# A change to a kernel

A Trainium2 kernel in raw Bass. Each change is traced through the code before it is run; then its result is given, and at the end why.

## The inputs

From the reference program:

~~~python
D_MODEL = 2048
BATCH = 1
SEQ = 256
DEPTH = 2
DEC_BATCH = 1
DEC_SEQ = 32
PAST_LEN = 256
CHUNK = 64
N_MIXERS = 2
N_LRU_LAYERS = (DEPTH + 1) // 2
N_POOL_LAYERS = DEPTH // 2
D_RNN = D_MODEL
LRU_HEADS = 8
LRU_BLOCK = D_RNN // LRU_HEADS
CONV_WIDTH = 4
LRU_C = 8.0
POOL_WINDOWS = (2, 4, 8, 16)
POOL_GROUPS = 4
POOL_GROUP_DIM = D_MODEL // POOL_GROUPS
POOL_STATE = max(POOL_WINDOWS) - 1
MOE_GROUPS = 4
MOE_EXPERTS_PER_GROUP = 4
N_EXPERTS = MOE_GROUPS * MOE_EXPERTS_PER_GROUP
MOE_TOP_K = 2
D_EXPERT = 512
DEEPNORM_ALPHA = (2.0 * DEPTH) ** 0.25
DEEPNORM_BETA = (8.0 * DEPTH) ** -0.25
LN_EPS = 1e-5
kernel_name = "hawk_pool_hmoe_stream_step"
F32 = jnp.float32
~~~

The reference program's inputs, by name, type and shape:

~~~text
x_prompt: float32 [1, 256, 2048]
x_sample: float32 [1, 32, 2048]
state_lru_h: float32 [1, 1, 2048]
state_lru_conv: float32 [1, 1, 3, 2048]
state_pool: float32 [1, 1, 15, 2048]
lru_w_in: float32 [1, 2048, 4096]
lru_conv_w: float32 [1, 4, 2048]
lru_conv_b: float32 [1, 2048]
lru_w_a: float32 [1, 8, 256, 256]
lru_b_a: float32 [1, 8, 256]
lru_w_x: float32 [1, 8, 256, 256]
lru_b_x: float32 [1, 8, 256]
lru_lambda: float32 [1, 2048]
lru_w_out: float32 [1, 2048, 2048]
pool_w: float32 [1, 4, 512, 512]
pool_scale: float32 [1, 2048]
ln_g: float32 [2, 2, 2048]
ln_b: float32 [2, 2, 2048]
moe_router_g_w: float32 [2, 2048, 4]
moe_router_g_b: float32 [2, 4]
moe_router_e_w: float32 [2, 2048, 16]
moe_router_e_b: float32 [2, 16]
moe_w_gate_up: float32 [2, 16, 2048, 1024]
moe_w_down: float32 [2, 16, 512, 2048]
~~~

## The kernel

This version passes the check below. Parts that the changes do not touch are left out, as marked.

~~~python
import numpy as np
import concourse.bass as bass
from concourse import mybir
from contextlib import ExitStack
F32 = mybir.dt.float32
F32R = mybir.dt.float32r
I32 = mybir.dt.int32
ALU = mybir.AluOpType
ACT = mybir.ActivationFunctionType
AX = mybir.AxisListType
D = 2048
KD = D // 128
TP, TS = 256, 32
T = TP + TS
TILES = [(0, 128), (128, 128), (256, 32)]
HEADS = 8
CW = 4
TG = TP + TS + CW - 1
SEAM = TP + CW - 2
UX = TG + CW - 1
NG, NE = 4, 4
FE = 512
KF = FE // 128
W = 96
ES = 64
MORE = (T - 1) // ES
# ... lines 27 to 30 left out
PT = TS + PW
# ... lines 32 to 41 left out
NPART, PART = 4, 1024
# ... lines 43 to 50 left out
WINDOW_POS = {we: sum(CHUNKS_OF[k] for k, _ in WINDOW_ORDER[:i]) for i, we in enumerate(WINDOW_ORDER)}
WINDOW_PARTS = [(kind, e, q) for kind, e in WINDOW_ORDER for q in range(CHUNKS_OF[kind] * PARTS_CHUNK)]
GU_END = [(WINDOW_POS["gu", e] + CHUNKS_OF["gu"]) * PARTS_CHUNK for e in range(NE)]
PAIRS = KD // 2
SLOT_GT_AT = PARTS_CHUNK * 4
TURN_ACT_AT = {GU_END[0] + 6: 0, **{GU_END[e] + 4: e for e in range(1, NE)}}
NEXT_AT = {GU_END[NE - 1] + 6 + q: q for q in range(PAIRS)}
# ... lines 58 to 63 stand in the diff
IN_BANK = (4, 5, 6, 7, 0, 1, 4, 5)
TAIL_BANK = 6
BACK_BANK = (0, 1, 5, 6, 7, 2, 3, 4)
QB = 32
# ... lines 68 to 72 left out
TGP = TG + 1
def ring_no(base, p, first):
    return base + p if first and p < NSLOT else base + p - 1
# ... lines 76 to 85 left out
class SelfOrder:
    def __init__(self, eng, sem):
        self.eng, self.sem, self.n, self.i, self.per = eng, sem, 0, None, 0
    def start(self, i, per):
        self.i, self.per, self.n = i, per, 0
    def __call__(self, ins):
        self.n += 1
        ins.then_inc(self.sem, 1)
        self.eng.wait_ge(self.sem, self.n if self.i is None else self.i * self.per + self.n)
    def also(self, ins):
        self.n += 1
        ins.then_inc(self.sem, 1)
    def check(self):
        assert self.n == self.per, (self.n, self.per)
def encoder_step(nc, A, O):
    ctx = ExitStack()
    with ctx:
        def sb(name, shape, dt=F32):
            return ctx.enter_context(nc.sbuf_tensor(name, shape, dt))
        def sem(name):
            return ctx.enter_context(nc.semaphore(name))
        with nc.sbuf_tensor("ring_lo", [128, NSLOT, SLOT], F32R) as ring_lo:
# ... lines 108 to 111 left out
        with nc.sbuf_tensor("ylo", [128, KD, T], F32R) as ylo:
            pass
        with nc.sbuf_tensor("gate_hi", [128, 3 * D], F32R) as gate_hi:
            pass
        xtok = sb("xtok", [128, 3, D])
        with nc.sbuf_tensor("uc_split", [128, 12 * TGP], F32R) as uc_split:
            pass
        arena = sb("arena", [128, 12 * TGP])
        prmT = sb("prmT", [128, 24 * KD])
# ... lines 121 to 125 left out
        ones = sb("ones", [128, 128])
# ... lines 127 to 129 left out
        before = sb("before", [128, 128])
        iota_i = sb("iota_i", [128, 128], I32)
        iota_f = sb("iota_f", [128, 128])
        tok_i = sb("tok_i", [128, 3], I32)
        vals = sb("vals", [128, 3, NV])
        tok, rank_vals, gate_vals = vals[:, :, 0:2], vals[:, :, 2:2 + NE], vals[:, :, 2 + NE:NV]
# ... lines 136 to 157 left out
        r4 = [sb(f"r4_{i}", [128, 3, 4]) for i in range(5)]
# ... lines 159 to 172 left out
        src_now = sb("src_now", [128, 1], I32)
# ... lines 174 to 181 left out
        ps = ctx.enter_context(nc.psum_tensor("ps", [128, 8, 512], F32))
        def carve(tensor, at, *shape):
            n = int(np.prod(shape))
            v = tensor[:, at:at + n]
            names = " ".join("abc"[:len(shape)])
            kw = {"abc"[i]: s for i, s in enumerate(shape[1:], 1)}
            return v.rearrange(f"p ({names}) -> p {names}", **kw) if len(shape) > 1 else v
        with nc.sbuf_tensor("work", [128, NPART * PART], F32) as work:
            pass
        whi = sb("whi", [128, NPART, PART], F32R)
        with nc.sbuf_tensor("xsel", [128, KD * NE * ES], F32) as xsel_f:
            pass
        operands = sb("operands", [128, KD * T], F32R)
        yhi = carve(operands, 0, KD, T)
        xsel = carve(xsel_f, 0, KD, NE * ES)
        up = carve(work, 0, FE)
        act = carve(work, FE, 2, KF * W)
        sel = carve(work, 1280, NE, ES)
        spread_to = carve(work, 1536, NE, W)
        slot_iota = carve(work, 1920, WINS * W)
        slot_gate = carve(work, 2688, WINS * NE)
        slot_rank = carve(work, 2720, (WINS + 1) * NE)
        slot_tok = carve(work, 2756, WINS, 2)
        slot_f = carve(work, 2772, 2, WINS)
        members = carve(work, 2788, 3, NG + NG * NE)
        rslot = carve(work, 2848, NE)
        last_block = carve(work, 3584, 512)
        Gh = members[:, :, 0:NG]
        best, second, masked = [carve(arena, 2816 + i * 60, 15, 4) for i in range(3)]
        top, runner, first_at = [carve(arena, 2996 + i * 15, 15) for i in range(3)]
# ... lines 212 to 222 stand in the diff
        prow_out = arena[0:PT, 0:D]
        UC, GG, GS, TR, TX, AA = [carve(arena, i * 2 * TGP, 2, TGP)[:, :, 0:TG] for i in range(6)]
        UC_all = carve(arena, 0, 2, TGP)
        UC_lo, UC_hi = [carve(uc_split, i * 2 * TGP, 2, TGP) for i in (3, 5)]
        gates_hi = gate_hi[:, KD * T:KD * T + 1024]
        TL = carve(sqm, 0, 2, TG)
        sq_last = [sqm[:, 0:T], sqm[:, T:2 * T], uext[:, 0, 0:T], uext[:, 1, 0:T]]
# ... lines 230 to 236 stand in the diff
        x_in = [sem(f"x_in{i}") for i in range(3)]
        prm_in, wr_in, pst_in, brow_in = sem("prm_in"), sem("wr_in"), sem("pst_in"), sem("brow_in")
        consts = sem("consts")
# ... lines 240 to 249 left out
        tr_act = {i: sem(f"tr_act{i}") for i in (0, 1, 2)}
# ... lines 251 to 265 left out
        sums_copied = sem("sums_copied")
        stat_done = {i: sem(f"stat_done{i}") for i in (0, 2)}
        var_ready = {i: sem(f"var_ready{i}") for i in (0, 2)}
        std_ready = {i: sem(f"std_ready{i}") for i in (0, 2)}
# ... lines 270 to 275 stand in the diff
        lg_done = sem("lg_done")
        ex_in = sem("ex_in")
        ex_out = sem("ex_out")
        oh_ready = sem("oh_ready")
# ... lines 280 to 287 left out
        x_out = [sem(f"x_out{i}") for i in two]
# ... lines 289 to 294 left out
        rows_turned = [sem(f"rows_turned{i}") for i in two]
# ... lines 296 to 321 left out
        x_rows = [nc.dram_tensor(f"x_rows{l}", (T, D), F32).ap() for l in two]
        n_rows = nc.dram_tensor("n_rows", (T, D), F32).ap()
# ... lines 324 to 334 left out
        def _(eng):
            xp, xs = A["x_prompt"][0], A["x_sample"][0]
            for i, (t0, m) in enumerate(TILES):
                src = xp[t0:t0 + m, :] if t0 < TP else xs
                eng.dma_start(xtok[0:m, i, :], src).then_inc(x_in[i], 16)
            def rows(v, src):
# ... lines 341 to 357 left out
            for h in range(HEADS):
                for j in range(3):
# ... lines 360 to 363 left out
                    if n == 0:
                        for q in range(PARTS_CHUNK):
                            eng.dma_start(dst[:, q * PART:(q + 1) * PART].rearrange("p (k c) -> p k c", c=256),
                                          w_in[:, 4 * q:4 * q + 4, D:D + 256]).then_inc(first_in[q], 16)
                            if q == 0:
                                norm_rows()
                    elif j < 2:
                        col = h * 256 + (D if j == 0 else 0)
# ... lines 372 to 375 left out
                    else:
                        for a, w in enumerate((w_a, w_x)):
# ... lines 378 to 392 left out
            def window_loads(l, group, seq, base, first=False):
# ... lines 394 to 396 left out
                for kind, e in WINDOW_ORDER:
                    for c in range(CHUNKS_OF[kind]):
                        w, per_expert = (gu_w[l], D * 2 * FE) if kind == "gu" else (dn_w[l], FE * D)
                        at = snap(group * (NE * per_expert) + (e * per_expert + c * 128 * SLOT))
# ... lines 401 to 406 stand in the diff
                        if first and l == 1 and NSLOT - NG <= p < NSLOT:
                            eng.wait_ge(chunks_done, HEADS + (p - 1))
                        else:
                            if first and NSLOT < p <= 2 * NSLOT:
                                held = p - NSLOT - 1
                            else:
                                held = p - NSLOT + (NG if first and l == 1 and p < NSLOT else 0)
                            eng.wait_ge(parts_used, snap(seq * PARTS_WIN + parts_before(l, held + 1)))
                        n = ring_no(base, p, first)
# ... lines 416 to 418 left out
            for l, base in enumerate((C_MOE0, C_MOE1)):
# ... lines 420 to 426 left out
                window_loads(l, 0, extra, base, first=True)
# ... lines 428 to 431 left out
                with eng.If(n_win > NG):
                    with eng.Fori(NG, n_win) as w:
                        g = eng.value_load(route_i[0:1, l, bass.ds(w - (NG - 1), 1)], min_val=0, max_val=NG - 1)
# ... lines 435 to 437 left out
                if l == 0:
# ... lines 439 to 443 left out
                    for c, landed in ((slice(0, D // 2), back_in), (slice(D // 2, D), back_late)):
                        for dst, (t0, m) in zip((xtok[:, 0, c], xtok[:, 2, c], xtok[W:128, 1, c]), TILES):
                            eng.dma_start(dst, n_rows[t0:t0 + m, c]).then_inc(landed, 16)
        @block.gpsimd
        def _(eng):
            eng.memset(ident[:, :], 0.0).then_inc(consts, 1)
            eng.memset(before[:, :], 1.0).then_inc(consts, 1)
            eng.memset(ones[:, :], 1.0).then_inc(consts, 1)
            eng.memset(share[:, :], 1.0 / (32 * D)).then_inc(consts, 1)
# ... lines 453 to 457 left out
            eng.iota(iota_i[:, :], pattern=[[1, 128]], base=0, channel_multiplier=0).then_inc(consts, 1)
            eng.iota(tok_i[:, :], pattern=[[128, 3]], base=0, channel_multiplier=1).then_inc(consts, 1)
            def moe(l):
# ... lines 461 to 467 stand in the diff
                        eng.wait_ge(rows_last[l], 1)
                    else:
                        eng.wait_ge(x_out[l], 48)
                        eng.wait_ge(dst_ready[l], turn)
                        eng.wait_ge(rows_ready[l], turn)
                    if l == 0:
                        eng.indirect_dma_start(n_rows, bass.IndirectOffsetOnAxis(dst_now[0:W, 0:1], 0), ZS, None,
                                               bounds_check=T - 1, oob_is_err=False)\
                           .then_inc(rows_out[l], 16)
                    else:
                        eng.indirect_dma_start(O["y_prompt"][0], bass.IndirectOffsetOnAxis(dst_now[0:W, 0:1], 0), ZS, None,
                                               bounds_check=TP - 1, oob_is_err=False).then_inc(rows_out[l], 16)
                        eng.indirect_dma_start(O["y_sample"][0], bass.IndirectOffsetOnAxis(dst_now[0:W, 1:2], 0), ZS, None,
                                               bounds_check=TS - 1, oob_is_err=False).then_inc(rows_out[l], 16)
                def window(turn, first=False):
                    if not first:
                        put(turn)
                    eng.wait_ge(x_out[l], 48)
# ... lines 486 to 506 left out
        def _(eng):
            for l in two:
                eng.dma_start(arena[l * KD:(l + 1) * KD, 0:512],
                              A["moe_router_g_w"][l].rearrange("(k p) g -> k (p g)", p=128)).then_inc(wr_in, 16)
                eng.dma_start(arena[l * KD:(l + 1) * KD, 512:2560],
# ... lines 512 to 515 left out
            def rows(v, src):
                r0, q = (v % 8) * KD, v // 8
                eng.dma_start(prow[r0:r0 + src.shape[0], q, :], src).then_inc(prm_in, 16)
            rows(V_CW, A["lru_conv_w"].rearrange("l w (b p) -> (l w b) p", p=128))
            rows(V_CB, A["lru_conv_b"].rearrange("l (b p) -> (l b) p", p=128))
            rows(V_BA, A["lru_b_a"].rearrange("l h (b p) -> (l h b) p", p=128))
            rows(V_BX, A["lru_b_x"].rearrange("l h (b p) -> (l h b) p", p=128))
            rows(V_LAM, A["lru_lambda"].rearrange("l (b p) -> (l b) p", p=128))
            def turn_in(n):
                q, t0 = n % 4, TILES[n // 4][0]
                eng.wait_ge(tr_full[0], n + 1)
                eng.activation(xT[:, 4 * q:4 * q + 4, t0:t0 + 128],
                               ps[:, IN_BANK[n], :].rearrange("p (k c) -> p k c", k=4), ACT.Copy).then_inc(tr_act[0], 1)
            def evacuate_rows(which, part):
                for n in part:
# ... lines 531 to 537 stand in the diff
            turn_in(4)
            def high_part(p):
                n, at = ((p // PARTS_HEAD) * 3 + (p % PARTS_HEAD) // PARTS_CHUNK if p < PARTS_LRU else
                         C_OUT + (p - PARTS_LRU) // PARTS_CHUNK), p % PARTS_CHUNK
# ... lines 542 to 550 left out
            eng.wait_ge(tr_act[0], 3)
# ... lines 552 to 554 left out
            eng.activation(xT[:, :, TP:T], ps[:, TAIL_BANK, :].rearrange("p (k c) -> p k c", k=KD), ACT.Copy)\
               .then_inc(tr_act[0], 1)
            eng.wait_ge(tr_act[0], 4)
# ... lines 558 to 562 left out
            eng.wait_ge(tr_act[0], 5)
# ... lines 564 to 576 left out
            eng.activation(prmT[:, 0:336], ps[:, 5, 0:336], ACT.Copy).then_inc(init_cp, 1)
# ... lines 578 to 581 left out
            for h in range(HEADS):
                if h == 1:
                    for l in two:
                        for a, name in enumerate(("ln_g", "ln_b")):
                            eng.dma_start(affine_of[:, l, a, :].rearrange("p (c j) -> p c j", c=4),
                                          A[name][l, 0].rearrange("(c p j) -> p c j", c=4, j=4)).then_inc(brow_in, 16)
                    for t0, m in TILES:
                        eng.dma_start(n_rows[t0:t0 + m, :].rearrange("t (a c) -> t a c", c=256),
                                      place[0:m, 0:256].unsqueeze(1).to_broadcast([m, D // 256, 256])).then_inc(back_in, 16)
# ... lines 591 to 617 left out
                for b in range(2):
                    blk = h * 2 + b
                    eng.activation(TR[:, b, :], ps[:, 4 + b, 0:TG], ACT.Tanh, scale=0.5,
                                   bias=half_ba[:, bass.ds(blk, 1)])
                    last = eng.activation(TX[:, b, :], ps[:, 6 + b, 0:TG], ACT.Tanh, scale=0.5,
                                          bias=half_bx[:, bass.ds(blk, 1)])
                last.then_inc(ri_read, 1)
                eng.wait_ge(ri_read, h + 2)
                for b in range(2):
                    blk = h * 2 + b
                    c = c_lam[:, bass.ds(blk, 1)]
# ... lines 629 to 655 left out
            def moe(l):
                if l == 0:
                    eng.wait_ge(brow_in, 128)
                eng.wait_ge(cols_ready, l + 1)
                def rows(i):
# ... lines 661 to 667 stand in the diff
                eng.wait_ge(ex_in, 2 * l + 1)
                eng.activation(r4[1][:, :, :], r4[0][:, :, :], ACT.Exp).then_inc(ex_out, 1)
                eng.wait_ge(ex_in, 2 * l + 2)
                eng.activation(r1[3][:, :, :], r1[2][:, :, :], ACT.Exp).then_inc(ex_out, 1)
                if l == 0:
# ... lines 673 to 677 left out
                    for j, o in enumerate(dst):
                        eng.dma_start(o.rearrange("(b p) -> b p", p=128), cstT[j:128:8, :]).then_inc(out_st, 16)
                eng.wait_ge(x_out[l], 48)
                eng.wait_ge(rows_in[l], 16)
                if l == 0:
                    for dst, name in zip(res_row[0], ("ln_g", "ln_b")):
                        eng.dma_start(dst, A[name][0, 0:1, :].to_broadcast([W, D])).then_inc(ln_row_in, 16)
                if l == 1:
                    for i, name in enumerate(("ln_g", "ln_b")):
                        eng.dma_start(ln_row[i], A[name][1, 1:2, :].to_broadcast([W, D])).then_inc(ln_row_in, 16)
                base = C_MOE0 if l == 0 else C_MOE1
                def even_rows(w, q):
                    eng.wait_ge(rows_turned[l], w * PAIRS + (q + 1))
                    for b in range(2):
                        k = 2 * q + b
                        last = eng.activation(xsel[:, k, :], ps[:, 6, b * 256:(b + 1) * 256], ACT.Identity,
                                              scale=affine_of[:, l, 0, k:k + 1], bias=affine_of[:, l, 1, k:k + 1])
                    last.then_inc(xsel_even[l], 1)
                def take_last(used):
                    for r, c in enumerate(LAST_OF_BANK):
# ... lines 698 to 703 left out
                def normalise(done, done_sem):
                    if l == 0:
                        eng.wait_ge(znorm_ready[l], done)
                        eng.activation(ZS, ZS, ACT.Identity, scale=zr[0:W, :], bias=zn[0:W, :]).then_inc(done_sem, 1)
                def window(w, first=False, own=False, ahead=False):
                    seq = w if l == 0 else w + act_extra[0]
                    parts0 = parts_base(l) + NPART
                    if not first:
# ... lines 712 to 723 left out
                    for e in range(NE):
                        eng.wait_ge(parts_used, seq * PARTS_WIN + (parts0 + GU_END[e]))
                        eng.activation(th[0:ES, :], ps[0:ES, e % 2, :], ACT.Tanh, scale=0.5)
                        eng.activation(up[0:ES, :], ps[ES:2 * ES, e % 2, :], ACT.Copy).then_inc(th_ready[l], 1)
                        eng.wait_ge(act_turned[l], w * (NE + 1) + (e + 2))
                        eng.activation(act[:, e % 2, :], ps[:, 6 + e % 2, 0:KF * W], ACT.Copy).then_inc(act_ready[l], 1)
                        if e == 0 and first and l == 1:
                            eng.wait_ge(slots_full, 3 * l + 3)
                            eng.dma_start(res_row[1][0], A["ln_g"][1, 0:1, :].to_broadcast([W, D])).then_inc(ln_row_in, 16)
                            eng.wait_ge(parts_used, seq * PARTS_WIN + (parts0 + (NSLOT + 1) * PARTS_CHUNK))
                            eng.dma_start(res_row[1][1], A["ln_b"][1, 0:1, :].to_broadcast([W, D])).then_inc(ln_row_in, 16)
# ... lines 735 to 748 left out
                if l == 0:
# ... lines 750 to 755 left out
                    for k in range(0, KD, 2):
                        eng.wait_ge(back_turned, k + 1)
                        g, b = (V_LNG + 1) * KD + k, (V_LNB + 1) * KD + k
                        eng.activation(xT[:, k, :], ps[:, BACK_BANK[k % 8], 0:T], ACT.Identity, scale=prmT[:, g:g + 1],
                                       bias=prmT[:, b:b + 1]).then_inc(x_ready[1], 1)
# ... lines 761 to 771 left out
            eng.dma_start(O["pool_sample"][0, 0], prow_out[TS:PT, :]).then_inc(out_st, 16)
# ... lines 773 to 777 left out
        def _(eng):
            mm = nc.tensor.matmul
# ... lines 780 to 787 left out
            def rows_of_x(which):
                for n in range(12):
                    i, q = n // 4, n % 4
                    t0, m = TILES[i]
                    if n == 4:
                        eng.wait_ge(cols_ready, which)
                    elif n >= 6:
                        eng.wait_ge(tr_act[which], n - 5)
# ... lines 796 to 810 left out
            eng.wait_ge(tr_act[0], 1)
# ... lines 812 to 815 left out
            eng.wait_ge(tr_act[0], 2)
# ... lines 817 to 887 left out
            def sum_blocks(n, r):
                for bank, ready, src in ((7, z_ready[n], [z[:, 4 * r + j, :] for j in range(4)]),
                                         (6, sq_ready[n], sq_of[n][4 * r:4 * r + 4])):
                    eng.wait_ge(ready, 4 * r + 4)
                    for j in range(4):
                        last = mm(ps[32 * j:32 * (j + 1), bank, 0:T], share[:, :], src[j], start=(r == 0),
# ... lines 894 to 900 left out
                for j in range(4):
                    at = (n // 2) * 20 * KD + 4 * r + j
                    last = mm(ps[32 * j:32 * (j + 1), 5, 0:T], wr_all[:, at:at + 31 * KD + 1:KD], z[:, 4 * r + j, :],
# ... lines 904 to 906 left out
            def total(n):
                eng.wait_ge(sums_copied, n + 2)
                for a, partial in enumerate((mean, msq)):
                    for i in range(3):
                        last = mm(ps[:, 7, 3 * a + i:3 * a + i + 1], partial[:, i * 128:(i + 1) * 128], ones[:, 0:1],
                                  start=True, stop=True)
                last.then_inc(stat_done[n], 1)
            for i in range(N_OUT):
# ... lines 915 to 917 left out
                if i == 1:
                    eng.wait_ge(router_ready, 1)
                    for l in two:
                        for a in range(2):
                            last = mm(ps[:, 5, 32 + (2 * l + a) * 20:32 + (2 * l + a + 1) * 20],
                                      scol[:, l, a:a + 1].to_broadcast([20, 128]), ident[0:20, 0:20], start=True, stop=True)
# ... lines 924 to 926 left out
                for q in range(PARTS_CHUNK):
# ... lines 928 to 933 left out
                    for k in range(4 * q, 4 * q + 4):
                        for b in range(2):
                            at = (k % 4) * 256 + b * 128
                            hi, lo = whi[:, part % NPART, at:at + 128], lo_at(n, q)[:, at:at + 128]
                            o = ps[:, (2 * i + b) % 4, 0:T]
                            mm(o, hi, yhi[:, k, :], start=(k == 0), stop=False)
                            mm(o, hi, ylo[:, k, :], start=False, stop=False)
                            last = mm(o, lo, yhi[:, k, :], start=False, stop=(k == KD - 1))
# ... lines 942 to 948 stand in the diff
                    last = mm(ps[0:m, 6, i * 32:i * 32 + 20], lgT[:, t0:t0 + m], fold[:, :], start=True, stop=True)
                last.then_inc(lg_done, 1)
                rows_of_x(1 + l)
                eng.wait_ge(oh_ready, 2 * l + 1)
                m = NG + NG * NE
                for i in range(3):
                    for j in range(i + 1):
                        last = mm(ps[:, 4, i * m:(i + 1) * m], (before if j == i else ones)[:, :], members[:, j, :],
# ... lines 957 to 963 left out
                def slots(at, wins, m, c0):
                    for w in wins:
                        for i in range(3):
# ... lines 967 to 990 stand in the diff
                        for e in range(NE):
                            last = nc.tensor.transpose(ps[0:ES, 7, e * W:(e + 1) * W], sel[0:W, e, :], ident[0:W, 0:W])
                        last.then_inc(act_turned[l], 1)
                    def turn_act(e):
                        eng.wait_ge(gated[l], w * NE + (e + 1))
                        eng.wait_ge(act_ready[l], w * (NE + 1) + 1)
                        for f in range(KF):
                            last = mm(ps[:, 6 + e % 2, f * W:(f + 1) * W], th[0:ES, :].rearrange("s (c p j) -> s c j p", c=2, j=2)[:, f // 2, f % 2, :],
                                      spread_to[0:ES, e, :], start=True, stop=True)
                        last.then_inc(act_turned[l], 1)
                    for i, (kind, e, q) in enumerate(WINDOW_PARTS):
                        p = i // PARTS_CHUNK
                        n, in_spare = ring_no(base, p, first), first and p == NSLOT
                        held = spare if in_spare else ring_at(n)
                        if first and i == FIRST_GATES_AT:
                            eng.wait_ge(gate_ready, l + 1)
                            slots(16, range(1), NE, 2 + NE)
                        if first and i == OVER_AT:
                            eng.wait_ge(oh_ready, 2 * l + 2)
                            for a in range(3):
                                for j in range(a + 1):
                                    mm(ps[:, 4, a * NG:(a + 1) * NG], (before if j == a else ones)[:, :],
                                       r4[4][:, j, :], start=(j == 0), stop=(j == a))
                            for j in range(3):
                                last = mm(ps[:, 4, 3 * NG:4 * NG], ones[:, :], r4[4][:, j, :],
                                          start=(j == 0), stop=(j == 2))
                            last.then_inc(cnt_done, 1)
                        if first and i == PLACES_AT:
# ... lines 1019 to 1021 left out
                            turn_spread()
                        if i in TURN_ACT_AT:
                            turn_act(TURN_ACT_AT[i])
                        if (own or first) and i in OWN_AT:
# ... lines 1026 to 1032 stand in the diff
                                eng.wait_ge(act_ready[l], w * (NE + 1) + (4 + r))
                            select_rows(w + 1, r)
                        if i % PARTS_CHUNK == 0:
                            if in_spare:
# ... lines 1037 to 1042 left out
                        if kind == "gu":
# ... lines 1044 to 1046 left out
                            for half in range(2):
                                last = mm(ps[half * ES:(half + 1) * ES, e % 2, :], xsel[:, k, e * ES:(e + 1) * ES],
                                          wt[:, half * 512:(half + 1) * 512], start=(k == 0), stop=(k == KD - 1),
                                          tile_position=(0, half * ES))
                        else:
# ... lines 1052 to 1054 left out
                            if e == 0 and q == 0:
                                if first:
# ... lines 1057 to 1063 left out
                            for r, f in products:
                                wt = held[:, (f % 2) * D:(f % 2 + 1) * D]
                                start, stop = e == 0 and f == 0, e == NE - 1 and f == KF - 1
                                c = LAST_OF_BANK[r]
                                for rows, slots0, d in ((0, 0, r), (QB, QB, r), (2 * QB, 2 * QB, r), (3 * QB, c * QB, 3)):
                                    last = mm(ps[rows:rows + QB, 2 + r, :], act[:, e % 2, f * W + slots0:f * W + slots0 + QB],
                                              wt[:, d * 512:(d + 1) * 512], start=start, stop=stop, tile_position=(0, rows))
                        last.then_inc(parts_used, 1)
                for w in range(FLAT):
                    window(w, first=w == 0, ahead=w < FLAT - 1)
# ... lines 1074 to 1077 left out
                if l == 0:
# ... lines 1079 to 1089 left out
                    for k in range(KD):
# ... lines 1091 to 1099 left out
                        zk, bank = xtok[:, 1, k * 128:(k + 1) * 128], BACK_BANK[k % 8]
                        mm(ps[:, bank, 0:TP], zk, place[:, 0:TP], start=False, stop=False)
                        mm(ps[:, bank, TP:T], zk, place[:, TP:T], start=False, stop=True).then_inc(back_turned, 1)
# ... lines 1103 to 1109 left out
            for g in range(NG):
# ... lines 1111 to 1120 left out
                for b in range(4):
                    if g >= 1:
                        eng.wait_ge(z_ready[2], 4 * (g - 1) + b + 1)
                    for k in range(4):
                        last = mm(ps[:, b, 0:T], wv[:, k, b * 128:(b + 1) * 128], pdiff[g % 2][:, k, :],
# ... lines 1126 to 1133 left out
        def _(eng):
            V = nc.vector
            link = SelfOrder(eng, vself)
            TS_, TT_, STT = V.tensor_scalar, V.tensor_tensor, V.scalar_tensor_tensor
            marks = []
            def signal(s, n=1):
                marks.append(0)
                c = len(marks)
                V.memset(mark[0:1, c:c + 1], 0.0).then_inc(s, n)
            V.memset(tiny[:, :], 1e-30)
            V.memset(uext[:, :, :], 0.0)
            V.memset(place[:, :], 0.0)
            V.memset(mean[:, :], 0.0)
            V.memset(wr_all[:, 40 * KD:], 0.0)
            V.memset(msq[:, :], 0.0)
            V.memset(valid[:, 0:2, :], 1.0)
            link(V.memset(valid[:, 2, :], 0.0))
            link(V.memset(valid[0:32, 2, :], 1.0))
            eng.wait_ge(consts, 8)
            link(V.tensor_copy(iota_f[:, :], iota_i[:, :]))
            V.memset(src_now[:, :], 1 << 20)
# ... lines 1155 to 1157 left out
            V.tensor_copy(gidx[:, :], iota_f[:, 0:4])
# ... lines 1159 to 1161 left out
            TS_(firstw[:, :], iota_f[:, 0:4], -1.0, 4.0, ALU.mult, ALU.add)
            link(TS_(rcount[:, :], iota_f[:, 0:16], 1.0, None, ALU.add))
# ... lines 1164 to 1177 left out
            for n in (1, 3, 5, 7):
                q, t0 = n % 4, TILES[n // 4][0]
                eng.wait_ge(tr_full[0], n + 1)
                V.tensor_copy(xT[:, 4 * q:4 * q + 4, t0:t0 + 128],
# ... lines 1182 to 1188 left out
            def low_of_x(k0, k1, t0, t1):
                for a, b in ((k0, min(k1, XLO_SPLIT)), (max(k0, XLO_SPLIT), k1)):
                    if a < b:
                        at = 1024 + (a % XLO_SPLIT) * T
                        slot = (SLOT0 + 2) % NSLOT if a < XLO_SPLIT else (SLOT0 + 5) % NSLOT
                        o = ring_lo[:, slot, at:at + (b - a) * T].rearrange("p (k t) -> p k t", t=T)[:, :, t0:t1]
                        ins = TT_(o, xT[:, a:b, t0:t1], yhi[:, a:b, t0:t1].bitcast(F32), ALU.subtract)
                return ins
            for q in range(4):
                eng.wait_ge(xs_hi, q + 1)
                ins = low_of_x(4 * q, 4 * q + 4, 0, TP)
                ins.then_inc(xs_lo, 1)
                low_part(q)
                if q == 0:
                    eng.wait_ge(xs_tail_hi, 1)
                    ins = low_of_x(0, KD, TP, T)
                    ins.then_inc(xs_tail_lo, 1)
# ... lines 1206 to 1238 left out
            for h in range(HEADS):
# ... lines 1240 to 1260 left out
                V.tensor_copy(cst[:, bass.ds(h * 2, 2), 3:6], uext[:, :, UX - 3:UX]).then_inc(uext_free, 1)
# ... lines 1262 to 1318 left out
            for part in range(NPART, PARTS_OUT):
# ... lines 1320 to 1322 left out
                if part == NPART + 1:
                    keep_state(HEADS - 1)
                    for l in two:
                        gain = prmT[:, (V_LNG + 2 * l) * KD:(V_LNG + 2 * l + 1) * KD]
                        ins = TT_(wrT[:, l, :, :], wrT[:, l, :, :], gain.unsqueeze(1).to_broadcast([128, 20, KD]), ALU.mult)
# ... lines 1328 to 1334 left out
            def layer_norm(n):
# ... lines 1336 to 1352 left out
                for i in range(3):
                    ins = STT(shift_of[:, i, :], srow[:, l, 0, :], tnmr[:, i:i + 1], srow[:, l, 1, :], ALU.mult, ALU.add)
                link(ins)
                eng.wait_ge(lg_done, l + 1)
                for i, (t0, m) in enumerate(TILES):
                    ins = STT(logit[0:m, i, :], ps[0:m, 6, i * 32:i * 32 + 20], trstd[0:m, i:i + 1], shift_of[0:m, i, :],
                              ALU.mult, ALU.add)
                link(ins)
            def bc(v, n):
                return v.to_broadcast([128, 3, n])
# ... lines 1363 to 1368 left out
            def moe(l):
# ... lines 1370 to 1374 left out
                TT_(r4[0][:, :, :], lg, tops[:, :, 0:1].to_broadcast([128, 3, 4]), ALU.subtract).then_inc(ex_in, 1)
# ... lines 1376 to 1379 left out
                for i in range(3):
                    ins = TT_(members[:, i, NG:].rearrange("p (g j) -> p g j", g=4),
                              Gh[:, i, :].unsqueeze(2).to_broadcast([128, 4, 4]), masked[:, 5 * i + 1:5 * i + 5, :], ALU.mult)
                ins.then_inc(oh_ready, 1)
                gw, over_g = r4[2], r4[4]
                pos, most, over, fit, both_fit, at_slot = r1[0], r1[1], r1[4], r1[8], r1[7], r1[6]
# ... lines 1386 to 1390 left out
                V.tensor_reduce(r1[2][:, :, 0], r4[3][:, :, :], AX.X, ALU.add).then_inc(ex_in, 1)
# ... lines 1392 to 1402 left out
                def settle():
# ... lines 1404 to 1406 left out
                    TT_(over_g[:, :, :], Gh, bc(over[:, :, :], 4), ALU.mult).then_inc(oh_ready, 1)
# ... lines 1408 to 1413 left out
                def overflow():
                    eng.wait_ge(cnt_done, 2 * l + 2)
                    block, first, slot = r1[1], r1[7], r1[0]
# ... lines 1417 to 1440 left out
                def one_hot(w0, w1):
                    for i in range(3):
                        iota = iota_f[:, 0:W] if w1 == 1 else slot_iota[:, w0 * W:w1 * W]
                        if w1 == 1:
                            ins = TS_(P[:, i, 0:W], iota, at_slot[:, i, :], fit[:, i, :], ALU.is_equal, ALU.mult)
                        else:
                            ins = TS_(P[:, i, w0 * W:w1 * W], iota, slotno[:, i, :], None, ALU.is_equal)
                    ins.then_inc(P_ready, 1)
# ... lines 1449 to 1489 left out
                def fetch_from(w):
                    V.tensor_copy(src_now[0:W, :], slot_src[0:W, bass.ds(w, 1)]).then_inc(src_ready[l], 1)
                def put_to(done):
                    for i in range(1 + l):
                        ins = V.tensor_copy(dst_now[0:W, i:i + 1], slot_dst[0:W, i, bass.ds(done - 1, 1)])
                    ins.then_inc(dst_ready[l], 1)
                def odd_rows(w, q):
                    eng.wait_ge(rows_turned[l], w * PAIRS + (q + 1))
                    for b in range(2):
                        k = 2 * q + b
                        ins = TS_(xsel[:, k, :], ps[:, 7, b * 256:(b + 1) * 256], affine_of[:, l, 0, k:k + 1],
                                  affine_of[:, l, 1, k:k + 1], ALU.mult, ALU.add)
                    ins.then_inc(xsel_odd[l], 1)
                def choose(lk, ranks):
                    lk(TS_(rslot[0:W, :], ranks, -1.0, None, ALU.add))
                    TT_(sel[0:W, :, :], iota_f[0:W, 0:ES].unsqueeze(1).to_broadcast([W, NE, ES]),
                        rslot[0:W, :].unsqueeze(2).to_broadcast([W, NE, ES]), ALU.is_equal).then_inc(sel_ready[l], 1)
# ... lines 1507 to 1511 left out
                def row_stats(done, b):
                    eng.wait_ge(z_done[l], done * 4 + (b + 1))
                    V.bn_stats(zstat[0:W, b, :], ZS[:, b * 512:(b + 1) * 512]).then_inc(vrow[l], 1)
# ... lines 1515 to 1526 left out
                def row_affine(h):
                    c = slice(h * 1024, (h + 1) * 1024)
                    STT(ZS[:, c], ZS[:, c], zmv[0:W, 0:1], ln_row[0][:, c], ALU.subtract, ALU.mult).then_inc(vaff[l], 1)
                def row_finish(done, h, done_sem):
                    c = slice(h * 1024, (h + 1) * 1024)
                    eng.wait_ge(vaff[l], done * 2 + (h + 1))
                    ins = STT(ZS[:, c], ZS[:, c], zr[0:W, :], ln_row[1][:, c], ALU.mult, ALU.add)
                    if h == 1:
                        ins.then_inc(done_sem, 1)
                def window(w, first=False, own=False, ahead=False):
# ... lines 1537 to 1551 left out
                    if first:
                        overflow()
                        if l == 0:
                            for a in range(WINS):
                                ins = TS_(slot_iota[:, a * W:(a + 1) * W], iota_f[:, 0:W], float(a * W), None, ALU.add)
# ... lines 1557 to 1575 left out
                    for e in range(NE):
                        eng.wait_ge(th_ready[l], w * NE + (e + 1))
                        lk(STT(th[0:ES, :], th[0:ES, :], 1.0, ps[0:ES, e % 2, :], ALU.add, ALU.mult))
                        TT_(th[0:ES, :], th[0:ES, :], up[0:ES, :], ALU.mult).then_inc(gated[l], 1)
                        if e == 0:
                            if first:
# ... lines 1582 to 1593 left out
                        if e == 1:
                            eng.wait_ge(ln_row_in, 32 + 64 * l)
                            if first:
# ... lines 1597 to 1599 left out
                            lk(STT(ZS, XS, ALPHA, res_row[l][0], ALU.mult, ALU.mult))
                            STT(ZS, res_row[l][1], ALPHA, ZS, ALU.mult, ALU.add).then_inc(kept[l], 1)
                        if e == 0:
                            eng.wait_ge(act_turned[l], w * (NE + 1) + 1)
                            choose(lk, slot_rank[0:W, bass.ds((w + 1) * NE, NE)])
                    if ahead:
                        for q in range(1, PAIRS, 2):
# ... lines 1607 to 1612 stand in the diff
                TT_(src_now[0:W, :], zn[0:W, :], ps[0:W, 5, 0:1], ALU.add).then_inc(src_ready[l], 1)
                choose(link, ps[0:W, 5, 2:2 + NE])
                gates()
                for q in range(1, PAIRS, 2):
                    odd_rows(0, q)
                for w in range(FLAT):
                    window(w, first=w == 0, ahead=w < FLAT - 1)
# ... lines 1620 to 1625 left out
                if l == 0:
# ... lines 1627 to 1629 left out
                    for t0, m in TILES:
                        TS_(place[0:W, t0:t0 + m], iota_f[0:W, 0:m], float(t0), slot_f[0:W, 0, bass.ds(n_win - 1, 1)],
                            ALU.add, ALU.is_equal)
# ... lines 1633 to 1646 left out
                else:
                    eng.wait_ge(znorm_ready[0], n_win)
                    for q in range(2, 4):
                        c = slice(q * 512, (q + 1) * 512)
                        TS_(ZS[:, c], ZS[:, c], zr[0:W, :], zn[0:W, :], ALU.mult, ALU.add).then_inc(z_done[0], 1)
                    dve_extra.append(eng.snap(n_win - NG))
            def pool_add(g):
# ... lines 1654 to 1656 left out
                for b in range(4):
                    k = 4 * g + b
                    c = V_SCALE * KD + k
                    STT(z[:, k, :], ps[:, b, 0:T], prmT[:, c:c + 1], z[:, k, :], ALU.mult, ALU.add)\
# ... lines 1661 to 1689 left out
            for k in range(1, KD, 2):
                eng.wait_ge(back_turned, k + 1)
                g, b = (V_LNG + 1) * KD + k, (V_LNB + 1) * KD + k
                TS_(xT[:, k, :], ps[:, BACK_BANK[k % 8], 0:T], prmT[:, g:g + 1], prmT[:, b:b + 1], ALU.mult, ALU.add).then_inc(x_odd, 1)
# ... lines 1694 to 1721 left out
~~~

## The check

Each version is built for the chip and then run in the instruction-level simulator with its race detector on. The run must end, and the outputs must be finite and agree with the reference within bounds. A version can fail by a data race, a semaphore race, a deadlock, NaN or inf, wrong values, a read of memory that it has not written, or a refusal by the build. The simulator fills memory that was never written with NaN and refuses most reads of bytes that still belong to an earlier tile. The race detector takes semaphore waits and drains, with what follows from them, as order. Queue order serves between TensorE's matmuls and transposes, except in the row-tile case below; on another engine it does not order a compute instruction's write after an earlier compute instruction's read, whatever the distance. It also counts as data races, when nothing orders them, two engines on one PSUM bank and 32-partition quadrant, reads included; two matmuls from different row tiles of one tiling mode into one bank and quadrant; and two Pool instructions in which different Q7 cores both read or both write the same 16 partitions, the cores being counted from each operand's start partition. A wait on an engine's compute instruction covers its earlier compute instructions. Most reads of SBUF or PSUM bytes last written under another tensor's name are refused, padding included.

## Change 1, to the kernel above

~~~diff
--- before.py
+++ after.py
@@ -58,6 +58,7 @@
 OWN_AT = {0: (0, 1), **{2 * q - 2: (q,) for q in range(2, PAIRS)}}
 FIRST_GATES_AT = 5
 OVER_AT = 7
+DIRECT = 2
 PLACES_AT = 24
 NV = 2 + 2 * NE
 ROW_BANK = (0, 1, 2, 3, 7, 5)
@@ -212,11 +213,15 @@
         pair = carve(arena, 3044, 3, 16)
         th = carve(arena, 0, FE)
         P = carve(arena, FE, 3, WINS * W)
-        XS, ZS = xtok[0:W, 0, :], xtok[0:W, 1, :]
+        XS, ZS = xtok[0:W, 2, :], xtok[0:W, 1, :]
+        tail_rows = xsel_f[0:TS, KD // 2 * NE * ES:KD // 2 * NE * ES + D]
+        token_rows = [xtok[:, 0, :], xtok[:, 1, :], tail_rows]
+        first_sel = carve(work, 0, 3, NE * ES)
+        first_rank = carve(arena, 3092, 3, NE)
         prow = carve(sqm, 0, 3, 128)
         xTf = xT[:, :, :].rearrange("p k t -> p (k t)")
         ln_row = [xTf[0:W, i * D:(i + 1) * D] for i in range(2)]
-        res_row = [ln_row, [arena[0:W, FE:FE + D], xtok[0:W, 2, :]]]
+        res_row = [ln_row, [arena[0:W, FE:FE + D], xtok[0:W, 0, :]]]
         wg_row = arena[0:2 * KD, 0:512].rearrange("k (p g) -> k p g", g=4)
         we_row = arena[0:2 * KD, 512:2560].rearrange("k (p g) -> k p g", g=16)
         pstrow = arena[0:120, 2560:2816].rearrange("r (a p) -> r a p", a=2)
@@ -230,7 +235,7 @@
         sq_of = {0: [arena[:, i * T:(i + 1) * T] for i in range(KD - 4)] + sq_last, 2: sq_last * (KD // 4)}
         xtf = xtok[:, :, :].rearrange("p i d -> p (i d)")
         yT = carve(xtf, 0, KD, T)
-        spare = xtf[:, D:3 * D]
+        spare = xtf[:, 0:2 * D]
         PX = PW + TP + PW + TS
         pext, pa, pb = [carve(xsel_f, i * 4 * PX, 4, PX) for i in range(3)]
         pdiff = [carve(work, 0, 4, T), carve(arena, D, 4, T)]
@@ -270,6 +275,7 @@
         router_sums, router_ready, cols_ready = sem("router_sums"), sem("router_ready"), sem("cols_ready")
         x_ready = {1: sem("x_ready1")}
         spare_in = sem("spare_in")
+        first_sel_ready = sem("first_sel_ready")
         two = range(2)
         lgT_done = sem("lgT_done")
         lgT_ready = sem("lgT_ready")
@@ -401,6 +407,7 @@
                         src = w[bass.ds(at, 128 * SLOT)].rearrange("(p f) -> p f", p=128)
                         if first and p == NSLOT:
                             eng.wait_ge(rows_in[l], 16)
+                            eng.wait_ge(rows_turned[l], DIRECT)
                             eng.dma_start(spare, src).then_inc(spare_in, 16)
                             p += 1
                             continue
@@ -461,7 +468,7 @@
                 def fetch(turn):
                     eng.wait_ge(x_out[l], 48)
                     eng.wait_ge(src_ready[l], turn)
-                    eng.indirect_dma_start(xtok[:, 0, :], None, x_rows[l], bass.IndirectOffsetOnAxis(src_now[:, 0:1], 0),
+                    eng.indirect_dma_start(xtok[:, 2, :], None, x_rows[l], bass.IndirectOffsetOnAxis(src_now[:, 0:1], 0),
                                            bounds_check=T - 1, oob_is_err=False).then_inc(rows_in[l], 16)
                 def put(turn=None):
                     if turn is None:
@@ -531,7 +538,7 @@
                     i, q = n // 4, n % 4
                     m = TILES[i][1]
                     eng.wait_ge(tr_full[which], n + 1)
-                    eng.activation(xtok[0:m, i, q * 512:(q + 1) * 512], ps[0:m, ROW_BANK[n % 6], :], ACT.Identity,
+                    eng.activation(token_rows[i][0:m, q * 512:(q + 1) * 512], ps[0:m, ROW_BANK[n % 6], :], ACT.Identity,
                                    scale=trstd[0:m, i:i + 1], bias=tnmr[0:m, i:i + 1]).then_inc(tr_act[which], 1)
             turn_in(0)
             turn_in(2)
@@ -661,7 +668,7 @@
                     t0, m = TILES[i]
                     evacuate_rows(1 + l, range(4 * i, 4 * i + 4))
                     eng.wait_ge(tr_act[1 + l], 4 * i + 4)
-                    eng.dma_start(x_rows[l][t0:t0 + m, :], xtok[0:m, i, :]).then_inc(x_out[l], 16)
+                    eng.dma_start(x_rows[l][t0:t0 + m, :], token_rows[i][0:m, :]).then_inc(x_out[l], 16)
                 rows(0)
                 rows(1)
                 rows(2)
@@ -942,7 +949,7 @@
                     last.then_inc(parts_used, 1)
             def stay_awake(n):
                 for _ in range(n):
-                    mm(ps[:, 2, 0:T], ones[:, :], prmT[:, 0:T], start=True, stop=True)
+                    mm(ps[:, 0, 0:256], ones[:, :], prmT[:, 0:256], start=True, stop=True)
             def moe(l):
                 eng.wait_ge(lgT_ready, l + 1)
                 for i, (t0, m) in enumerate(TILES):
@@ -967,24 +974,35 @@
                             last = mm(ps[0:W, 5, at + w * m:at + (w + 1) * m], P[:, i, w * W:(w + 1) * W],
                                       vals[:, i, c0:c0 + m], start=(i == 0), stop=(i == 2))
                     last.then_inc(slots_full, 1)
-                def select_rows(w, q):
-                    if q == 0:
+                def feature_block(rows, k):
+                    return rows.rearrange("s (c p j) -> s c j p", c=4, j=4)[:, k // 4, k % 4, :]
+                def select_first(q):
+                    for b in range(2):
+                        k = 2 * q + b
+                        for i, (t0, m) in enumerate(TILES):
+                            last = mm(ps[:, 6 + q % 2, b * 256:(b + 1) * 256], feature_block(token_rows[i], k)[0:m, :],
+                                      first_sel[0:m, i, :], start=(i == 0), stop=(i == 2))
+                    last.then_inc(rows_turned[l], 1)
+                def select_rows(w, q, begin=0):
+                    if q == begin:
                         eng.wait_ge(rows_in[l], w * 16 + 16)
                         eng.wait_ge(sel_ready[l], w * 2 + 1)
                     if q >= 2:
                         eng.wait_ge(xsel_odd[l] if q % 2 else xsel_even[l], w * (PAIRS // 2) + (q // 2))
                     for b in range(2):
                         k = 2 * q + b
-                        last = mm(ps[:, 6 + q % 2, b * 256:(b + 1) * 256], XS.rearrange("s (c p j) -> s c j p", c=4, j=4)[:, k // 4, k % 4, :],
+                        last = mm(ps[:, 6 + q % 2, b * 256:(b + 1) * 256], feature_block(XS, k),
                                   sel[0:W, :, :].rearrange("p e j -> p (e j)"), start=True, stop=True)
                     last.then_inc(rows_turned[l], 1)
+                eng.wait_ge(tr_act[1 + l], 7)
+                stay_awake(2)
                 eng.wait_ge(P_ready, 2 * l + 1)
                 eng.wait_ge(tr_act[1 + l], 12)
                 slots(0, range(1), 2 + NE, 0)
                 eng.wait_ge(tr_act[1 + l], 12)
                 if l == 0:
                     eng.wait_ge(cstT_ready, 1)
-                stay_awake(8)
+                eng.wait_ge(first_sel_ready, l + 1)
                 def window(w, first=False, own=False, ahead=False):
                     seq = w if l == 0 else w + pe_extra[0]
                     def turn_spread():
@@ -1026,7 +1044,10 @@
                             for r in OWN_AT[i]:
                                 if r < 2 and not first:
                                     eng.wait_ge(act_ready[l], w * (NE + 1) + (r - 1))
-                                select_rows(w, r)
+                                if first and r < DIRECT:
+                                    select_first(r)
+                                else:
+                                    select_rows(w, r, DIRECT if first else 0)
                         if ahead and i in NEXT_AT:
                             r = NEXT_AT[i]
                             if r < 2:
@@ -1607,6 +1628,13 @@
                             odd_rows(w + 1, q)
                     lk.check()
                 one_hot(0, 1)
+                link(TT_(r4[3][:, :, :], rank_vals, bc(fit[:, :, :], 4), ALU.mult))
+                link(TT_(first_rank[:, :, :], r4[3][:, :, :], Gh[:, :, 0:1].to_broadcast([128, 3, 4]), ALU.mult))
+                for i in range(3):
+                    ins = TT_(first_sel[:, i, :].rearrange("p (e j) -> p e j", e=NE),
+                              iota_f[:, 1:ES + 1].unsqueeze(1).to_broadcast([128, NE, ES]),
+                              first_rank[:, i, :].unsqueeze(2).to_broadcast([128, NE, ES]), ALU.is_equal)
+                ins.then_inc(first_sel_ready, 1)
                 settle()
                 eng.wait_ge(slots_full, 3 * l + 1)
                 link(TS_(zn[0:W, :], ps[0:W, 5, 1:2], -OUTSIDE, OUTSIDE, ALU.mult, ALU.add))
~~~

### Trace

1. The diff in order.
- `DIRECT = 2`: a constant.
- `XS` moves from `xtok[0:W, 0, :]` to `xtok[0:W, 2, :]`. New views are `tail_rows` (xsel_f), `token_rows`, `first_sel` (work 0..768) and `first_rank` (arena 3092..3104). `res_row[1][1]` moves to xtok 0.
- `spare` moves from xtok 1–2 to xtok 0–1.
- `first_sel_ready`: a new semaphore.
- The spare load gains a wait on `rows_turned[l]` at 2.
- `fetch` gathers into `xtok[:, 2, :]`.
- `evacuate_rows` and the `x_rows` stores use `token_rows`.
- `stay_awake` goes to bank 0, 256 columns, twice, earlier.
- `select_first` takes q 0 and 1 of the first window (banks 6, 7). `select_rows` begins at q=2 there.
- Vector builds `first_rank` and `first_sel` after `one_hot(0, 1)`.

2. Bounds of the views. `tail_rows` starts at 8·4·64 = 2048 and ends at 4096, exactly the width KD·NE·ES = 4096 of `xsel_f`. `pair` ends at 3044+48 = 3092, where `first_rank` starts; it ends at 3104, inside 12·292 = 3504. `first_sel` ends at 768, below `sel` at 1280, and overlaps `up` (0..512) and `act` (from 512). No growth in space.

3. Does `tail_rows` trample live data? `xsel_f` is opened and closed just before `operands`, so the two share bytes and columns 2048..4095 lie over yhi. ACT writes the tail only after `eng.wait_ge(tr_full[which], n + 1)`, an increment of PE's row transposes. PE issues those after the output projection that reads yhi, and a wait on an engine's compute instruction covers its earlier compute instructions. In layer 1 the same columns held `pa` and `pb`, whose results reach the logits before `cols_ready`. Other readers are in lines left out. Nothing printed shows a clash.

4. Is the tail overwritten while still needed? Blocks k=8..15 of `xsel` are written from q=4 on. `even_rows(0, 4)` waits for `rows_turned[l]` at 5, and PE has issued both `select_first` calls before its fifth increment. The x_rows store of the tail is covered on ACT by `eng.wait_ge(x_out[l], 48)`. On DVE it is covered through PE's `rows_in` wait, since gpsimd fetches only after x_out 48. Closed.

5. The spare load now writes xtok 0 and 1. Their readers are the x_rows stores, covered by rows_in ≥ 16 behind x_out 48, and `select_first` q=0 and q=1, covered by `eng.wait_ge(rows_turned[l], DIRECT)`. Can that wait hang? `select_first` runs at i=0 of the first window and needs `first_sel_ready`, tr_act 12 and no later ring chunk. No cycle appears. `ZS` in xtok 1 and `res_row[1][1]` in xtok 0 keep the relation to spare that xtok 1 and xtok 2 had: the second ln_b load waits for `parts0 + (NSLOT + 1) * PARTS_CHUNK`, past the spare chunk.

6. The new Vector work. `r4[3]` is written, then linked, then `first_rank` is linked, then three compares are issued, the last incrementing. `fit` and `rank_vals` are already operands there. An unplaced token has rank·fit = 0 and iota runs 1..64, so its row of `first_sel` is zero; rank 1 selects slot 0, matching `choose`. `first_sel` meets older `work`/`whi` reads only from stages already waited for. `up` and `act` are written later by ACT after parts_used counts that follow `select_first` on PE. Shapes: the out view is [128, 4, 64] and both operands broadcast to it. Closed.

7. PSUM. `stay_awake(2)` writes bank 0. `ROW_BANK` uses bank 0 at n=0 and n=6, and `eng.wait_ge(tr_act[1 + l], 7)` covers the evacuation of n=6. n=7..11 use banks 1, 2, 3, 7, 5. `select_first` uses banks 6 and 7; bank 7's row (n=10) is covered by tr_act 12, and bank 6's logits were read before oh_ready. The groups there start with start=(i == 0), one bank half at a time, each finished before the next begins. Closed.

8. The moved gather. Who writes all 96 rows of `XS` before PE reads them? The source index is `zn + ps[0:W, 5, 0:1]`, with zn = -OUTSIDE·valid + OUTSIDE, so an empty slot gets an index beyond T-1. With `bounds_check=T - 1, oob_is_err=False` such a row transfers nothing and keeps its old bytes. Rows 96..127 hold `1 << 20` and are skipped too, but XS stops at 96.

9. Old bytes under the former layout: `xtok[0:128, 0, :]` had just been evacuated over all 128 partitions (tile 0, m=128), so an empty slot held finite rows and a zero in `sel` removed them. Under the new layout the target is xtok tile 2. Its input load is `xtok[0:m, i, :]` with m=32, and its evacuation now goes to `tail_rows`, so no MoE step writes it before the gather. Partitions 32..95 depend on something earlier.

10. What is there in layer 0? `ylo` and `gate_hi` are opened and closed just before `xtok`, so all three share a start. xtok tile 2 is columns 4096..6143. `ylo` covers up to KD·T = 4608, and `gates_hi` is `gate_hi[:, 4608:5632]`. So those bytes on partitions 32..95 belong, where written at all, to `ylo` or `gate_hi`. Could the spare load initialise them? It used to cover tile 2, and even then after rows_in; it now covers tiles 0 and 1. Could `yT`? It ends at column 4608, leaving tile 2 columns 512..2047 untouched. The reload `xtok[:, 2, c]` from n_rows comes at the end of layer 0 and serves layer 1 only. No fill of `xtok[32:W, 2, :]` is in the diff; some writers stand in lines left out.

11. Is window 0 of layer 0 likely to have an empty slot? 288 tokens over four groups average 72, against W=96. Unless group 0 draws 96 or more, some slots above 71 or so are empty, all beyond partition 31. PE's first `select_rows` is q=2, k=4: `feature_block(XS, 4)` reads columns 512..1023 of tile 2 over 96 partitions, which is xtf 4608..5119, inside the `gates_hi` range. Before the gather, those bytes were last written under another name or never. A zero in `sel` does not help, since the read itself is refused; were it let through, NaN times zero would still be NaN in every column.

12. Ranking. Ordering, banks, bounds and values hold on the printed lines. The fault met first is the layer 0 read of stale `xtok[32:96, 2, :]` by `select_rows(0, 2)`, independent of schedule, given an empty slot and no fill in the unseen lines. The forecast is a refused read of bytes not written as xtok; NaN is the next possibility.

Verdict before the run: it reads memory that it has not written, or goes out of bounds (chance of passing: 14 in 100).

### Result

The version produced NaN or inf.

~~~text
NonfiniteError: xtok has 5120 nan elements, 41.66666666666667%
~~~

## Trying a fix

Steps 9 to 12 found this. The message's 5120 NaN elements at 41.67 % imply a 12288-element read: 96 rows by 128 columns of `xtok`, with 40 rows never filled. A repair must make `XS` finite before the gather; `src_ready` already orders Vector's earlier writes before it.

~~~diff
--- before.py
+++ after.py
@@ -1637,4 +1637,5 @@
                 ins.then_inc(first_sel_ready, 1)
                 settle()
+                V.memset(XS, 0.0)
                 eng.wait_ge(slots_full, 3 * l + 1)
                 link(TS_(zn[0:W, :], ps[0:W, 5, 1:2], -OUTSIDE, OUTSIDE, ALU.mult, ALU.add))
~~~

The memset gives all 96 rows of `XS` zeros, and the gather waits for `src_ready`, a later Vector increment, so skipped rows stay zero. Vector has already waited for `lg_done`, behind the projection's reads of `ylo`, and no semaphore or space is added. The risks are a left-out user of `xtok` tile 2, a zero row in the normalisation, and a second fault in later windows or layer 1 that the NaN hid. The printed order makes a pass more likely than not. Chance of passing: 72 in 100.

The patched version passed the check.

The run confirms that finite bytes in `XS` before the gather close the fault; the patched version was not run on a chip. It cures and adds no wait, but it clears more than needed: all 2048 columns, rows that the gather then fills, and both layers, though the printed reload `xtok[:, 2, c]` already fills tile 2 for layer 1. Vector does that extra work ahead of `src_ready`. The try's "never filled" is shown only for the block that the message counts: columns 0 to 511 lie in `yT`.

## Why change 1 failed

The rule is the check's NaN fill: a row that the bounds check skips keeps its old bytes, and a zero in `sel` does not help, because zero times NaN is NaN. Before the change `XS` was tile 0, evacuated on all 128 partitions. On a chip the rows hold leftover bytes: harmless if finite, ruinous if NaN or inf, so harm there is unsettled.

The trace in hindsight. The predicted refusal did not occur; the run reported NaN, which step 12 ranked second. The cause was otherwise reached: steps 8 and 9 found the empty rows of the moved gather.

Step 11 is false in "the read itself is refused", and step 12 in forecasting "a refused read". Both placed the failure at the first `select_rows` call, k=4, over columns that share addresses with `gates_hi`. The message does not name the block, and the writers of `gates_hi` are left out, so the printed text does not settle which block was read, or why no earlier read was refused.

Steps 3 and 10 leaned on left-out lines. The result settles that empty slots exist beyond partition 31.

To carry over. When a gather that skips out-of-range rows moves to another buffer, check that every row and column the matmul reads there was filled beforehand, since a zero in the selection matrix does not cancel NaN.
